# A change to a kernel

A Trainium2 kernel in Tile. Each change is traced through the code before it is run; then its result is given, and at the end why.

## The inputs

From the reference program:

~~~python
D_MODEL = 1024
BATCH = 1
SEQ = 512
DEPTH = 1
D_MIX = D_MODEL
D_ATTN = D_MIX // 2
D_LRU = D_MIX - D_ATTN
HEAD_DIM = 64
N_ATTN_HEADS = D_ATTN // HEAD_DIM
N_LRU_BLOCKS = 8
LRU_BLOCK = D_LRU // N_LRU_BLOCKS
CONV_WIDTH = 4
RG_C = 8.0
MOBA_BLOCK = 256
MOBA_TOPK = 3
Q_CHUNK = 32
D_IN = 4 * D_ATTN + 2 * D_LRU
EPS = 1e-6
kernel_name = "hybrid_moba_rglru_adaln"
_drawn_inputs = setup_inputs
def setup_inputs(seed: int = 0) -> dict:
    key = jax.random.key(seed)
    ks = jax.random.split(key, 20)
    f32 = jnp.float32
    L = DEPTH
    nrm = lambda k, shape, s: jax.random.normal(k, shape, f32) * s
    u = jax.random.uniform(ks[13], (L, D_LRU), f32, 0.9, 0.999)
    a0 = u ** (1.0 / RG_C)
    return {
        "x": jax.random.normal(ks[0], (BATCH, SEQ, D_MODEL), f32),
        "c": jax.random.normal(ks[1], (BATCH, D_MODEL), f32),
        "norm_w": 1.0 + nrm(ks[2], (L, D_MODEL), 0.05),
        "ada_w": nrm(ks[3], (L, D_MODEL, 3 * D_MODEL), D_MODEL ** -0.5),
        "ada_b": nrm(ks[4], (L, 3 * D_MODEL), 0.01),
        "w_in": nrm(ks[5], (L, D_MODEL, D_IN), D_MODEL ** -0.5),
        "conv_w": nrm(ks[6], (L, CONV_WIDTH, D_LRU), CONV_WIDTH ** -0.5),
        "conv_b": nrm(ks[7], (L, D_LRU), 0.01),
        "rg_a_w": nrm(ks[8], (L, N_LRU_BLOCKS, LRU_BLOCK, LRU_BLOCK), LRU_BLOCK ** -0.5),
        "rg_a_b": nrm(ks[9], (L, D_LRU), 0.01),
        "rg_x_w": nrm(ks[10], (L, N_LRU_BLOCKS, LRU_BLOCK, LRU_BLOCK), LRU_BLOCK ** -0.5),
        "rg_x_b": nrm(ks[11], (L, D_LRU), 0.01),
        "rg_lambda": jnp.log(a0) - jnp.log1p(-a0),
        "attn_out_norm_w": 1.0 + nrm(ks[14], (L, D_ATTN), 0.05),
        "lru_out_norm_w": 1.0 + nrm(ks[15], (L, D_LRU), 0.05),
        "w_out": nrm(ks[16], (L, D_MIX, D_MODEL), D_MIX ** -0.5),
        "final_norm_w": 1.0 + nrm(ks[17], (D_MODEL,), 0.05),
    }
def setup_inputs(seed=0):
    import zlib
    import numpy as np
    out = dict(_drawn_inputs(seed))
    spreads = {}
    factors = {'ada_b': 4.631,
     'conv_b': 8.0,
     'rg_a_b': 59.939,
     'rg_x_b': 23.333,
     'attn_out_norm_w': 3.379,
     'lru_out_norm_w': 3.894}
    for name, (base, spread) in spreads.items():
        noise = np.random.default_rng([zlib.crc32(name.encode()), seed]).standard_normal(out[name].shape)
        drawn = base * np.exp(spread * noise) if base else spread * noise
        out[name] = __import__('jax').numpy.asarray(drawn.astype(out[name].dtype))
    for name, factor in factors.items():
        out[name] = (out[name] * factor).astype(out[name].dtype)
    return out
~~~

## The kernel

This version passes the check below.

~~~python
from contextlib import ExitStack
import numpy as np
import concourse.bass as bass
import concourse.tile as tile
from concourse import mybir
from concourse._compat import with_exitstack
from concourse.masks import make_identity
F32 = mybir.dt.float32
F32R = mybir.dt.float32r
AF = mybir.ActivationFunctionType
OP = mybir.AluOpType
AX = mybir.AxisListType
P = 128
S = 512
D = 1024
KT = D // P
NT = S // P
HD = 64
EPS = 1e-6
NEG = -3e38
FIRST = [8, 9, 10, 11, 0, 4, 16]
REST = [17, 18, 19, 1, 5, 12, 20, 21, 13, 22, 23, 2, 6, 14, 3, 7, 15]
_V = [("c", 8), ("nw", 8), ("bsh", 8), ("bsc", 8), ("cw", 16), ("cb", 4), ("ba", 4), ("bx", 4),
      ("lam", 4), ("wa", 4), ("wl", 4)]
VOFF, NV = {}, 0
for _n, _w in _V:
    VOFF[_n] = (NV, NV + _w)
    NV += _w
@with_exitstack
def hybrid_kernel(ctx, tc, x, vecs, ada_ss, ada_g, bgate, w1, wt, gw, w_out, fnw, out):
    nc = tc.nc
    V, A, G, T = nc.vector, nc.scalar, nc.gpsimd, nc.tensor
    nosync = mybir.DependencyInfo(mybir.DependencyClass.NoSync, mybir.DependencyReason.DATA)
    cp = ctx.enter_context(tc.tile_pool(name="cp", bufs=1))
    sb = ctx.enter_context(tc.tile_pool(name="sb", bufs=2))
    pp = ctx.enter_context(tc.tile_pool(name="pp", bufs=2, space=bass.MemoryType.PSUM))
    ph = ctx.enter_context(ExitStack())
    late = {"pool": ph.enter_context(tc.tile_pool(name="first", bufs=2))}
    LATE = ("ada", "p0", "p1", "p2", "p3", "zs", "t0h", "t0l", "t1h", "t1l", "t2h", "t2l", "t3")
    BUFS = {"raw": 3, "wh": 3, "wl": 3, "ada": 7, "h": 8, "qk": 6, "zs": 2, "p0": 2, "p1": 2, "p2": 2, "p3": 2, "p8": 5, "junk": 1, "tmp": 4,
            "t0h": 2, "t0l": 2, "t1h": 2, "t1l": 2, "t2h": 2, "t2l": 2, "t3": 2}
    cnt = [0]
    def st(shape, tag, dt=F32):
        cnt[0] += 1
        return (late["pool"] if tag in LATE else sb).tile(shape, dt, tag=tag, bufs=BUFS[tag], name=f"{tag}_{cnt[0]}")
    def ps(tag, shape=(P, S)):
        cnt[0] += 1
        return pp.tile(list(shape), F32, tag=tag, bufs=2, name=f"ps_{tag}_{cnt[0]}")
    def const(shape, name, dt=F32):
        return cp.tile(shape, dt, tag=name, name=name)
    runs = {"set": None, "now": [], "before": []}
    def act(o, i, f, group=None, **kw):
        ins = A.activation(o, i, f, **kw)
        if group is not None:
            if runs["set"] != group:
                if runs["now"]:
                    runs["before"] = runs["now"]
                runs["set"], runs["now"] = group, []
            for b in runs["before"]:
                tc.add_manual_dep(ins.ins, b.ins.name, nosync, reason="activation table")
            runs["now"].append(ins)
        return ins
    def f32(ap):
        return ap.bitcast(F32)
    def sub_lo(eng, o, full, hi):
        eng.tensor_tensor(o, full, f32(hi), op=OP.subtract)
    vec = const([P, NV], "vec")
    nc.sync.dma_start(vec, vecs)
    def vc(name, i=None, n=1):
        a, b = VOFF[name]
        return vec[:, a:b] if i is None else vec[:, a + i:a + i + n]
    ident = const([P, P], "ident")
    make_identity(nc, ident)
    ones = const([P, P], "ones")
    G.memset(ones, 1.0)
    eps = const([P, 1], "eps")
    G.memset(eps, EPS)
    mhalf = const([P, NT], "mhalf")
    G.memset(mhalf, -0.5)
    DW = 512
    dist = const([P, DW], "dist")
    G.iota(dist, pattern=[[8, DW]], base=-8 * 384, channel_multiplier=-8, allow_small_or_imprecise_dtypes=True)
    G.affine_select(dist, dist, pattern=[[-1, DW]], base=384, channel_multiplier=1,
                    compare_op=OP.is_ge, fill=NEG)
    sc = const([P, KT], "sc")
    act(sc, vc("c"), AF.Sigmoid, "sigmoid")
    V.tensor_tensor(sc, sc, vc("c"), op=OP.mult)
    mb = const([P, KT, 2], "mb")
    V.tensor_copy(mb[:, :, 0], vc("bsh"))
    V.scalar_tensor_tensor(mb[:, :, 1], vc("bsc"), 1.0, vc("nw"), op0=OP.add, op1=OP.mult)
    whalf = const([P, 2, 4], "whalf")
    V.tensor_scalar(whalf[:, 0], vc("wa"), 0.5, None, op0=OP.mult)
    V.tensor_scalar(whalf[:, 1], vc("wl"), 0.5, None, op0=OP.mult)
    ada_t = {}
    def load_ada(j):
        ada_t[j] = []
        for h in range(2):
            t = st([P, 4, 2 * P], "ada")
            nc.sync.dma_start(t, ada_ss[j, h])
            ada_t[j].append(t)
    w1raw = {}
    def load_w1(k):
        w1raw[k] = st([P, 7 * P], "raw")
        nc.sync.dma_start(w1raw[k], w1[k])
    xs = []
    for t in range(NT):
        xt = st([P, D], "qk")
        nc.sync.dma_start(xt, x[t * P:(t + 1) * P])
        xs.append(xt)
    load_ada(0)
    load_w1(0)
    load_ada(1)
    load_w1(1)
    load_ada(2)
    load_w1(2)
    xT = [st([P, 4, S], "p8") for _ in range(2)]
    ss = const([P, NT], "ss")
    act(ss[:, 0:1], eps, AF.Sqrt, "sqrt")
    warm = ps("pt", (P, NT, P))
    for i in range(32):
        T.transpose(warm[:, i % NT], ident, ident)
    for t in range(NT):
        junk = st([P, D], "wl")
        act(junk, xs[t], AF.Square, accum_out=ss[:, t:t + 1])
        act(ss[:, t:t + 1], ss[:, t:t + 1], AF.Sqrt, "sqrt", scale=1.0 / D, bias=eps)
        V.reciprocal(ss[:, t:t + 1], ss[:, t:t + 1])
        V.tensor_scalar(xs[t], xs[t], ss[:, t:t + 1], None, op0=OP.mult)
        for h in range(2):
            b = ps(("acc", "pv", "s", "pt")[t], (P, 4, P))
            for i in range(4):
                T.transpose(b[:, i], xs[t][:, (4 * h + i) * P:(4 * h + i + 1) * P], ident)
            dst = xT[h][:, :, t * P:(t + 1) * P]
            if h == 0:
                act(dst, b, AF.Copy)
            else:
                V.tensor_copy(dst, b)
    hh, hl = {}, {}
    hiT = [st([P, 2, S], "h", F32R) for _ in range(4)]
    loT = [st([P, 2, S], "h", F32R) for _ in range(4)]
    AB = const([P, KT, 2], "AB")
    pv4 = [ps("acc"), ps("acc"), ps("pv"), ps("pv")]
    pq0, pk0, pxl0 = ps("s"), ps("s"), ps("pt")
    def modulate(j):
        acc = st([P, 2, 2 * P], "tmp")
        for k in range(KT):
            src = ada_t[j][k // 4][:, k % 4]
            o = acc[:, k % 2]
            if k < 2:
                V.tensor_scalar(o, src, sc[:, k:k + 1], None, op0=OP.mult)
            else:
                V.scalar_tensor_tensor(o, src, sc[:, k:k + 1], o, op0=OP.mult, op1=OP.add)
        pa = ps("pt", (P, 2, 2, P))
        for i in range(2):
            for k in range(2):
                T.transpose(pa[:, i, k], acc[:, k, i * P:(i + 1) * P], ident)
        mod = AB[:, j]
        junk = st([P, 2, P], "junk")
        act(junk, pa[:, 0], AF.Copy, accum_out=mod[:, 0:1])
        act(junk, pa[:, 1], AF.Identity, scale=vc("nw", j), accum_out=mod[:, 1:2])
        V.tensor_tensor(mod, mod, mb[:, j], op=OP.add)
        hf = st([P, S], "tmp")
        act(hf, xT[j // 4][:, j % 4], AF.Identity, scale=mod[:, 1:2], bias=mod[:, 0:1])
        hh[j], hl[j] = hiT[j // 2][:, j % 2], loT[j // 2][:, j % 2]
        act(hh[j], hf, AF.Copy)
        sub_lo(V, hl[j], hf, hh[j])
    def first(j):
        wh = st([P, 7 * P], "wh", F32R)
        wl = st([P, 7 * P], "wl", F32R)
        act(wh, w1raw[j], AF.Copy)
        sub_lo(G, wl, w1raw[j], wh)
        for a_, b_ in ((hh, wh), (hl, wh), (hh, wl)):
            s0 = j == 0 and b_ is wh and a_ is hh
            s1_ = j == KT - 1 and b_ is wl
            for n, pt_ in enumerate((pq0, pk0, pxl0)):
                T.matmul(pt_, b_[:, (4 + n) * P:(5 + n) * P], a_[j], start=s0, stop=s1_)
            for t in range(NT):
                T.matmul(pv4[t], a_[j][:, t * P:(t + 1) * P], b_[:, :4 * P], start=s0, stop=s1_)
    modulate(0)
    for j in range(KT):
        if 2 <= j < KT - 1:
            load_ada(j + 1)
            load_w1(j + 1)
        if j + 1 < KT:
            modulate(j + 1)
        first(j)
    lam = vc("lam")
    sp = const([P, 8, 4], "sp")
    ab, m, e, d2, s1, s2, pol, csp = (sp[:, i] for i in range(8))
    V.scalar_tensor_tensor(ab, lam, -1.0, lam, op0=OP.mult, op1=OP.max)
    tc.keep_in_program_order(act(e, ab, AF.Exp, "exp", scale=-1.0))
    V.tensor_scalar(m, lam, -1.0, 0.0, op0=OP.mult, op1=OP.max)
    V.tensor_scalar(d2, e, 2.0, None, op0=OP.add)
    V.reciprocal(d2, d2)
    V.tensor_tensor(s1, e, d2, op=OP.mult)
    V.tensor_tensor(s2, s1, s1, op=OP.mult)
    V.tensor_scalar(pol, s2, 2.0 / 15, 2.0 / 13, op0=OP.mult, op1=OP.add)
    for n in (11, 9, 7, 5, 3, 1):
        V.tensor_tensor(pol, pol, s2, op=OP.mult)
        V.tensor_scalar(pol, pol, 2.0 / n, None, op0=OP.add)
    V.tensor_tensor(pol, pol, s1, op=OP.mult)
    V.tensor_tensor(csp, m, pol, op=OP.add)
    V.tensor_scalar(csp, csp, 8.0, None, op0=OP.mult)
    nsp = const([P, 2, 4], "nsp")
    V.tensor_scalar(nsp[:, 0], csp, -1.0, None, op0=OP.mult)
    V.tensor_scalar(nsp[:, 1], csp, -2.0, None, op0=OP.mult)
    ph.close()
    late["pool"] = ctx.enter_context(tc.tile_pool(name="later", bufs=2))
    chunks = {}
    def load_chunk(i):
        r = st([P, KT, P], "raw")
        nc.sync.dma_start(r, wt[i])
        h_ = st([P, KT, P], "wh", F32R)
        l_ = st([P, KT, P], "wl", F32R)
        act(h_, r, AF.Copy)
        sub_lo(V if i % 2 else G, l_, r, h_)
        chunks[i] = (h_, l_)
    nxt = [0]
    def ahead(i):
        while nxt[0] < len(REST) and nxt[0] <= i:
            load_chunk(nxt[0])
            nxt[0] += 1
    def project(n, tag="acc"):
        i = REST.index(n)
        ahead(i + 2)
        h_, l_ = chunks.pop(i)
        o = ps(tag)
        for k in range(KT):
            T.matmul(o, h_[:, k], hh[k], start=k == 0, stop=False)
            T.matmul(o, h_[:, k], hl[k], start=False, stop=False)
            T.matmul(o, l_[:, k], hh[k], start=False, stop=k == KT - 1)
        return o
    vh = [const([P, S], f"vh{t}", F32R) for t in range(3)]
    vl = [const([P, S], f"vl{t}", F32R) for t in range(3)]
    v3 = const([P, S], "v3")
    lsum = const([P, 8, NT], "lsum")
    mneg = const([P, 8, NT], "mneg")
    def evac_v():
        for t in range(3):
            act(vh[t], pv4[t], AF.Copy)
            sub_lo(V, vl[t], pv4[t], vh[t])
        act(v3, pv4[3], AF.Copy)
    def evac_qk(p, pq, pk):
        q = st([P, 2, S], "qk", F32R)
        k1 = st([P, 2, S], "qk", F32R)
        k2 = st([P, 2, S], "qk", F32R)
        r = (slice(0, HD), slice(HD, P))
        for i in range(2):
            sl = 2.0 ** (2 * p + i + 1)
            act(q[r[i], i], pq[r[i]], AF.Copy, scale=sl)
            V.scalar_tensor_tensor(q[r[1 - i], i], pq[r[i]], sl, f32(q[r[i], i]), op0=OP.mult, op1=OP.subtract)
        for i in range(2):
            act(k1[r[i], i], pk[r[i]], AF.Copy)
            V.tensor_tensor(k1[r[1 - i], i], pk[r[i]], f32(k1[r[i], i]), op=OP.subtract)
        for i in range(2):
            act(k2[r[1 - i], i], pk[r[i]], AF.Copy)
            V.tensor_tensor(k2[r[i], i], pk[r[i]], f32(k1[r[i], i]), op=OP.subtract)
        return q, k1, k2
    def head_scores(hd, qk):
        p, i = divmod(hd, 2)
        q, k1, k2 = qk
        slope = 2.0 ** -(hd + 1)
        res = []
        for t in range(NT):
            w = (t + 1) * P
            wm = max(w, 2 * P)
            b = ps("s")
            T.matmul(b[:, :wm], q[:, i, t * P:(t + 1) * P], k1[:, i, :wm], start=True, stop=False)
            T.matmul(b[:, :wm], q[:, i, t * P:(t + 1) * P], k2[:, i, :wm], start=False, stop=True)
            pr = st([P, w], f"p{t}")
            V.tensor_tensor_reduce(pr[:, :w], b[:, :w], dist[:, 384 - t * P:384 - t * P + w], scale=-slope / 8,
                                   scalar=3.4e38, op0=OP.add, op1=OP.min, accum_out=mneg[:, hd, t:t + 1])
            act(pr[:, :w], pr[:, :w], AF.Exp, "exp", scale=-1.0, bias=mneg[:, hd, t:t + 1],
                accum_out=lsum[:, hd, t:t + 1])
            V.reciprocal(lsum[:, hd, t:t + 1], lsum[:, hd, t:t + 1])
            G.tensor_scalar(pr[:, :w], pr[:, :w], lsum[:, hd, t:t + 1], 1.0, op0=OP.mult, op1=OP.mult)
            res.append(pr)
        return res
    def head_out(hd, pr):
        p = hd // 2
        pt = []
        for kt in range(NT):
            w = S - kt * P
            b = ps("pt")
            for t in range(kt, NT):
                T.transpose(b[:, (t - kt) * P:(t - kt + 1) * P], pr[t][:, kt * P:(kt + 1) * P], ident)
            if kt < 3:
                h_ = st([P, w], f"t{kt}h", F32R)
                l_ = st([P, w], f"t{kt}l", F32R)
                act(h_, b[:, :w], AF.Copy)
                sub_lo(V, l_, b[:, :w], h_)
                pt.append((h_, l_))
            else:
                f_ = st([P, w], "t3")
                V.tensor_copy(f_, b[:, :w])
                pt.append(f_)
        o = ps("pv")
        vs = slice(p * P, (p + 1) * P)
        for kt in range(3):
            h_, l_ = pt[kt]
            T.matmul(o[:, kt * P:], vh[kt][:, vs], h_, start=kt == 0, stop=False)
            T.matmul(o[:, kt * P:], vh[kt][:, vs], l_, start=False, stop=False)
            T.matmul(o[:, kt * P:], vl[kt][:, vs], h_, start=False, stop=False)
        T.matmul(o[:, 3 * P:], v3[:, vs], pt[3], start=False, stop=True)
        return o
    def gate_z(o, pz):
        t = st([P, S], "tmp")
        act(t, pz, AF.Tanh, "exp", scale=0.5)
        V.scalar_tensor_tensor(o, t, 1.0, pz, op0=OP.add, op1=OP.mult)
    def lru_in(i, pxl, xc):
        act(xc[:, i], pxl, AF.Identity, scale=vc("cw", 12 + i), bias=vc("cb", i))
        for d in range(1, 4):
            V.scalar_tensor_tensor(xc[:, i, d:], pxl[:, :S - d], vc("cw", (3 - d) * 4 + i), xc[:, i, d:],
                                   op0=OP.mult, op1=OP.add)
    def lru_gates(i, xc, r, g):
        xh = st([P, S], "tmp", F32R)
        xl = st([P, S], "tmp", F32R)
        act(xh, xc[:, i], AF.Copy)
        sub_lo(V, xl, xc[:, i], xh)
        for n, (o, bias) in enumerate(((r, "ba"), (g, "bx"))):
            b = ps("acc")
            T.matmul(b, wbh[:, 4 * n + i], xh, start=True, stop=False)
            T.matmul(b, wbh[:, 4 * n + i], xl, start=False, stop=False)
            T.matmul(b, wbl[:, 4 * n + i], xh, start=False, stop=True)
            act(o[:, i], b, AF.Sigmoid, "sigmoid", bias=vc(bias, i))
    wbd = st([P, 8, P], "raw")
    G.memset(wbd, 0.0)
    for g in range(2):
        for h in range(2):
            nc.sync.dma_start(wbd[h * HD:(h + 1) * HD, 4 * g:4 * g + 4, h * HD:(h + 1) * HD], gw[g, h])
    wbh = st([P, 8, P], "wh", F32R)
    wbl = st([P, 8, P], "wl", F32R)
    ahead(1)
    evac_v()
    qk0 = evac_qk(0, pq0, pk0)
    xc = st([P, 4, S], "p8")
    r_ = st([P, 4, S], "p8")
    g_ = st([P, 4, S], "p8")
    lru_in(0, pxl0, xc)
    act(wbh, wbd, AF.Copy)
    sub_lo(G, wbl, wbd, wbh)
    lru_gates(0, xc, r_, g_)
    for i in range(1, 4):
        lru_in(i, project(16 + i), xc)
        lru_gates(i, xc, r_, g_)
    th = st([P, 4, S], "p8")
    a_ = st([P, 4, S], "p8")
    for i in range(4):
        act(th[:, i], r_[:, i], AF.Tanh, "sigmoid", scale=csp[:, i:i + 1])
    for i in range(4):
        act(a_[:, i], r_[:, i], AF.Exp, "exp", scale=nsp[:, 0, i:i + 1])
        act(r_[:, i], r_[:, i], AF.Exp, "exp", scale=nsp[:, 1, i:i + 1])
        V.scalar_tensor_tensor(th[:, i], r_[:, i], 1.0, th[:, i], op0=OP.add, op1=OP.mult)
        G.tensor_tensor(g_[:, i], g_[:, i], xc[:, i], op=OP.mult)
    for i in range(4):
        act(th[:, i], th[:, i], AF.Sqrt, "sqrt")
        G.tensor_tensor(g_[:, i], g_[:, i], th[:, i], op=OP.mult)
        V.tensor_tensor_scan(g_[:, i], a_[:, i], g_[:, i], initial=0.0, op0=OP.mult, op1=OP.add)
    yl = g_
    pr0 = [head_scores(i, qk0) for i in range(2)]
    gi = const([P, D], "gi")
    G.memset(gi, 0.0)
    nc.sync.dma_start(gi[0:1], bgate)
    for k in range(KT):
        t = st([P, D], "raw")
        nc.sync.dma_start(t, ada_g[k * P:(k + 1) * P])
        V.scalar_tensor_tensor(gi, t, sc[:, k:k + 1], gi, op0=OP.mult, op1=OP.add)
    def attend(hd, pr, zs, yzf, sq):
        p, i = divmod(hd, 2)
        r = slice(i * HD, (i + 1) * HD)
        o = head_out(hd, pr)
        V.scalar_tensor_tensor(yzf[r], zs[r], whalf[r, 0, p:p + 1], o[r], op0=OP.mult, op1=OP.mult)
        act(sq[r], o[r], AF.Square)
    stat = const([P, 2, S], "stat")
    yz = {}
    def pair(p, qk, pr, filler):
        zs = st([P, S], "zs")
        gate_z(zs, project(12 + p))
        if pr is None:
            pr = [head_scores(2 * p + i, qk) for i in range(2)]
        filler()
        yzf = st([P, S], "tmp")
        sq = stat[:, 0] if p == 0 else st([P, S], "tmp")
        for i in range(2):
            attend(2 * p + i, pr[i], zs, yzf, sq)
        act(yz["ah"][:, p], yzf, AF.Copy)
        sub_lo(V, yz["al"][:, p], yzf, yz["ah"][:, p])
        if p:
            G.tensor_tensor(stat[:, 0], stat[:, 0], sq, op=OP.add)
    def lru_out(i):
        zs = st([P, S], "tmp")
        gate_z(zs, project(20 + i))
        sq = stat[:, 1] if i == 0 else st([P, S], "tmp")
        act(sq, yl[:, i], AF.Square)
        if i:
            G.tensor_tensor(stat[:, 1], stat[:, 1], sq, op=OP.add)
        V.scalar_tensor_tensor(zs, zs, whalf[:, 1, i:i + 1], yl[:, i], op0=OP.mult, op1=OP.mult)
        act(yz["lh"][:, i], zs, AF.Copy)
        sub_lo(V, yz["ll"][:, i], zs, yz["lh"][:, i])
    rs = const([P, 2, NT], "rs")
    def row_stat(i):
        b = ps("pt", (P, NT, P))
        for t in range(NT):
            T.transpose(b[:, t], stat[:, i, t * P:(t + 1) * P], ident)
        V.tensor_reduce(rs[:, i], b, axis=AX.X, op=OP.add)
        V.tensor_scalar(rs[:, i], rs[:, i], 1.0 / S, EPS, op0=OP.mult, op1=OP.add)
        G.tensor_tensor(rs[:, i], rs[:, i], mhalf, op=OP.pow)
    yz["lh"] = st([P, 4, S], "p8", F32R)
    yz["ll"] = st([P, 4, S], "p8", F32R)
    qk = {}
    def next_qk(p):
        pq = project(p)
        pk = project(4 + p)
        qk[p] = evac_qk(p, pq, pk)
    next_qk(1)
    yz["ah"] = st([P, 4, S], "p8", F32R)
    yz["al"] = st([P, 4, S], "p8", F32R)
    pair(0, qk0, pr0, lambda: None)
    lru_out(0)
    lru_out(1)
    def f1():
        lru_out(2)
        lru_out(3)
        next_qk(2)
    pair(1, qk[1], None, f1)
    pair(2, qk[2], None, lambda: next_qk(3))
    gb = const([P, D], "gb")
    def gate_bcast():
        for n in range(2):
            b = ps("acc")
            T.matmul(b, ones, gi[:, n * S:(n + 1) * S], start=True, stop=True)
            V.tensor_copy(gb[:, n * S:(n + 1) * S], b)
    gate_bcast()
    woh, wol = {}, {}
    where = {4: ("ada", "ada"), 5: ("wh", "wl"), 6: ("wh", "wl"), 7: ("wh", "wl"),
             0: ("h", "h"), 1: ("h", "h"), 2: ("h", "h"), 3: ("h", "h")}
    def load_wo(c):
        r = st([P, D], "raw")
        nc.sync.dma_start(r, w_out[c * P:(c + 1) * P])
        G.tensor_tensor(r, r, gb, op=OP.mult)
        if c == 4:
            w2 = st([P, 2, D], "p8", F32R)
            woh[c], wol[c] = w2[:, 0], w2[:, 1]
        else:
            woh[c] = st([P, D], where[c][0], F32R)
            wol[c] = st([P, D], where[c][1], F32R)
        act(woh[c], r, AF.Copy)
        sub_lo(V, wol[c], r, woh[c])
    xo = []
    def fl():
        for c in (4, 5, 6, 7):
            load_wo(c)
    pair(3, qk[3], None, lambda: None)
    fl()
    row_stat(1)
    for c in range(4):
        load_wo(c)
    fw = st([P, D], "raw")
    nc.sync.dma_start(fw, fnw.to_broadcast([P, D]))
    for t in range(NT):
        xt = st([P, D], "qk")
        nc.sync.dma_start(xt, x[t * P:(t + 1) * P])
        xo.append(xt)
    row_stat(0)
    def outproj(b, yh, yl_, c0, t, n):
        ts_, ns = slice(t * P, (t + 1) * P), slice(n * S, (n + 1) * S)
        for i in range(4):
            c = c0 + i
            T.matmul(b, yh[:, i, ts_], woh[c][:, ns], start=i == 0, stop=False)
            T.matmul(b, yl_[:, i, ts_], woh[c][:, ns], start=False, stop=False)
            T.matmul(b, yh[:, i, ts_], wol[c][:, ns], start=False, stop=i == 3)
    fs = const([P, NT, 2], "fs")
    for t in range(NT):
        for n in range(2):
            ns = slice(n * S, (n + 1) * S)
            b = ps("acc")
            outproj(b, yz["lh"], yz["ll"], 4, t, n)
            V.scalar_tensor_tensor(xo[t][:, ns], b, rs[:, 1, t:t + 1], xo[t][:, ns], op0=OP.mult, op1=OP.add)
    for t in range(NT):
        for n in range(2):
            ns = slice(n * S, (n + 1) * S)
            b = ps("s" if n else "pv")
            outproj(b, yz["ah"], yz["al"], 0, t, n)
            V.scalar_tensor_tensor(xo[t][:, ns], b, rs[:, 0, t:t + 1], xo[t][:, ns], op0=OP.mult, op1=OP.add)
            junk = st([P, S], "tmp")
            act(junk, xo[t][:, ns], AF.Square, accum_out=fs[:, t, n:n + 1])
        f = fs[:, t, 0:1]
        V.tensor_tensor(f, f, fs[:, t, 1:2], op=OP.add)
        act(f, f, AF.Sqrt, "sqrt", scale=1.0 / D, bias=eps)
        V.reciprocal(f, f)
        for n in range(2):
            ns = slice(n * S, (n + 1) * S)
            V.scalar_tensor_tensor(xo[t][:, ns], xo[t][:, ns], f, fw[:, ns], op0=OP.mult, op1=OP.mult)
            nc.sync.dma_start(out[t * P:(t + 1) * P, ns], xo[t][:, ns])
TC = {"schedule_with_timeline_sim": True}
def _layout(i):
    g = {k: np.asarray(v) for k, v in i.items()}
    def cols(a):
        return a.reshape(-1, P).T
    ada = g["ada_w"][0]
    w = g["w_in"][0].reshape(KT, P, 24, P)
    parts = {
        "c": cols(g["c"][0]), "nw": cols(g["norm_w"][0]), "bsh": cols(g["ada_b"][0, :D]),
        "bsc": cols(g["ada_b"][0, D:2 * D]), "cw": cols(g["conv_w"][0]), "cb": cols(g["conv_b"][0]),
        "ba": cols(g["rg_a_b"][0]), "bx": cols(g["rg_x_b"][0]), "lam": cols(g["rg_lambda"][0]),
        "wa": cols(g["attn_out_norm_w"][0]), "wl": cols(g["lru_out_norm_w"][0]),
    }
    gates = np.stack([g["rg_a_w"][0], g["rg_x_w"][0]]).reshape(2, 4, 2, HD, HD)
    a = {
        "x": g["x"][0],
        "vecs": np.concatenate([parts[n] for n, _ in _V], axis=1),
        "ada_ss": ada[:, :2 * D].reshape(2, 4, P, 2, KT, P).transpose(4, 0, 2, 1, 3, 5).reshape(KT, 2, P, 4, 2 * P),
        "ada_g": ada[:, 2 * D:],
        "bgate": g["ada_b"][:, 2 * D:],
        "w1": w[:, :, FIRST].reshape(KT, P, len(FIRST) * P),
        "wt": w[:, :, REST].transpose(2, 1, 0, 3),
        "gw": gates.transpose(0, 2, 3, 1, 4),
        "w_out": g["w_out"][0],
        "fnw": g["final_norm_w"].reshape(1, D),
    }
    return {k: np.ascontiguousarray(v) for k, v in a.items()}
def kernel(**inputs):
    import concourse.bacc as _bacc
    from concourse.bass_utils import run_bass_kernel_spmd as _run
    nc = _bacc.Bacc("TRN2", target_bir_lowering=False, num_devices=1)
    arrays, args = {}, []
    for name, a in _layout(inputs).items():
        arrays[f"in_{name}"] = a
        args.append(nc.dram_tensor(f"in_{name}", a.shape, mybir.dt.from_np(a.dtype), kind="ExternalInput").ap())
    o = nc.dram_tensor("out_y", (S, D), F32, kind="ExternalOutput").ap()
    with tile.TileContext(nc, **TC) as tc:
        hybrid_kernel(tc, *args, o)
    r = _run(nc, [arrays], core_ids=[0])
    return r.results[0]["out_y"].reshape(1, S, D)
~~~

## The check

Each version is built for the chip and then run in the instruction-level simulator with its race detector on. The run must end, and the outputs must be finite and agree with the reference within bounds. A version can fail by a data race, a semaphore race, a deadlock, NaN or inf, wrong values, a read of memory that it has not written, or a refusal by the build. The simulator fills memory that was never written with NaN and refuses most reads of bytes that still belong to an earlier tile. Tile gives a tile its slot at its first write; tiles of one tag take their slots in the order in which the code first writes them, while other ready work may be reordered; a deadlock over slots is found when the kernel is built.

## Change 1, to the kernel above

~~~diff
--- before.py
+++ after.py
@@ -16,10 +16,14 @@
 KT = D // P
 NT = S // P
 HD = 64
+MANUAL = {mybir.EngineType.PE}
 EPS = 1e-6
 NEG = -3e38
 FIRST = [8, 9, 10, 11, 0, 4, 16]
-REST = [17, 18, 19, 1, 5, 12, 20, 21, 13, 22, 23, 2, 6, 14, 3, 7, 15]
+REST = [1, 5, 12, 17, 18, 13, 19, 2, 6, 20, 21, 14, 3, 7, 22, 23, 15]
+FS, FT = 1, 1
+FA = [7, 5, 5, 6, 6, 6, 4, 4]
+FC = [6, 6, 6, 6, 6, 6, 4, 0]
 _V = [("c", 8), ("nw", 8), ("bsh", 8), ("bsc", 8), ("cw", 16), ("cb", 4), ("ba", 4), ("bx", 4),
       ("lam", 4), ("wa", 4), ("wl", 4)]
 VOFF, NV = {}, 0
@@ -36,8 +40,8 @@
     pp = ctx.enter_context(tc.tile_pool(name="pp", bufs=2, space=bass.MemoryType.PSUM))
     ph = ctx.enter_context(ExitStack())
     late = {"pool": ph.enter_context(tc.tile_pool(name="first", bufs=2))}
-    LATE = ("ada", "p0", "p1", "p2", "p3", "zs", "t0h", "t0l", "t1h", "t1l", "t2h", "t2l", "t3")
-    BUFS = {"raw": 3, "wh": 3, "wl": 3, "ada": 7, "h": 8, "qk": 6, "zs": 2, "p0": 2, "p1": 2, "p2": 2, "p3": 2, "p8": 5, "junk": 1, "tmp": 4,
+    LATE = ("ada", "junk", "ag", "p0", "p1", "p2", "p3", "zs", "t0h", "t0l", "t1h", "t1l", "t2h", "t2l", "t3")
+    BUFS = {"raw": 3, "wh": 3, "wl": 3, "ada": 7, "h": 8, "qk": 6, "zs": 2, "p0": 2, "p1": 2, "p2": 2, "p3": 2, "p8": 5, "ag": 2, "junk": 1, "tmp": 4,
             "t0h": 2, "t0l": 2, "t1h": 2, "t1l": 2, "t2h": 2, "t2l": 2, "t3": 2}
     cnt = [0]
     def st(shape, tag, dt=F32):
@@ -64,6 +68,7 @@
         return ap.bitcast(F32)
     def sub_lo(eng, o, full, hi):
         eng.tensor_tensor(o, full, f32(hi), op=OP.subtract)
+    ctx.enter_context(tc.manual_schedule(engines=MANUAL))
     vec = const([P, NV], "vec")
     nc.sync.dma_start(vec, vecs)
     def vc(name, i=None, n=1):
@@ -140,7 +145,7 @@
     AB = const([P, KT, 2], "AB")
     pv4 = [ps("acc"), ps("acc"), ps("pv"), ps("pv")]
     pq0, pk0, pxl0 = ps("s"), ps("s"), ps("pt")
-    def modulate(j):
+    def chain(j):
         acc = st([P, 2, 2 * P], "tmp")
         for k in range(KT):
             src = ada_t[j][k // 4][:, k % 4]
@@ -149,6 +154,8 @@
                 V.tensor_scalar(o, src, sc[:, k:k + 1], None, op0=OP.mult)
             else:
                 V.scalar_tensor_tensor(o, src, sc[:, k:k + 1], o, op0=OP.mult, op1=OP.add)
+        return acc
+    def modulate(j, acc):
         pa = ps("pt", (P, 2, 2, P))
         for i in range(2):
             for k in range(2):
@@ -175,14 +182,21 @@
                 T.matmul(pt_, b_[:, (4 + n) * P:(5 + n) * P], a_[j], start=s0, stop=s1_)
             for t in range(NT):
                 T.matmul(pv4[t], a_[j][:, t * P:(t + 1) * P], b_[:, :4 * P], start=s0, stop=s1_)
-    modulate(0)
+            yield
+    acc = chain(0)
+    modulate(0, acc)
     for j in range(KT):
         if 2 <= j < KT - 1:
             load_ada(j + 1)
             load_w1(j + 1)
         if j + 1 < KT:
-            modulate(j + 1)
-        first(j)
+            acc = chain(j + 1)
+        steps = first(j)
+        next(steps)
+        next(steps)
+        if j + 1 < KT:
+            modulate(j + 1, acc)
+        next(steps)
     lam = vc("lam")
     sp = const([P, 8, 4], "sp")
     ab, m, e, d2, s1, s2, pol, csp = (sp[:, i] for i in range(8))
@@ -219,16 +233,32 @@
         while nxt[0] < len(REST) and nxt[0] <= i:
             load_chunk(nxt[0])
             nxt[0] += 1
-    def project(n, tag="acc"):
-        i = REST.index(n)
-        ahead(i + 2)
-        h_, l_ = chunks.pop(i)
-        o = ps(tag)
-        for k in range(KT):
-            T.matmul(o, h_[:, k], hh[k], start=k == 0, stop=False)
-            T.matmul(o, h_[:, k], hl[k], start=False, stop=False)
-            T.matmul(o, l_[:, k], hh[k], start=False, stop=k == KT - 1)
-        return o
+    queue = []
+    def fill(n):
+        while n > 0 and queue:
+            name, gen = queue[0]
+            try:
+                next(gen)
+                n -= 1
+            except StopIteration:
+                queue.pop(0)
+    def need(name):
+        while any(q[0] == name for q in queue):
+            fill(1)
+    def project(n, done, tag="acc"):
+        def gen():
+            i = REST.index(n)
+            ahead(i + 2)
+            h_, l_ = chunks.pop(i)
+            o = ps(tag)
+            for k in range(KT):
+                T.matmul(o, h_[:, k], hh[k], start=k == 0, stop=False)
+                T.matmul(o, h_[:, k], hl[k], start=False, stop=False)
+                T.matmul(o, l_[:, k], hh[k], start=False, stop=k == KT - 1)
+                if k == KT - 1:
+                    done(o)
+                yield
+        queue.append((n, gen()))
     vh = [const([P, S], f"vh{t}", F32R) for t in range(3)]
     vl = [const([P, S], f"vl{t}", F32R) for t in range(3)]
     v3 = const([P, S], "v3")
@@ -239,27 +269,31 @@
             act(vh[t], pv4[t], AF.Copy)
             sub_lo(V, vl[t], pv4[t], vh[t])
         act(v3, pv4[3], AF.Copy)
-    def evac_qk(p, pq, pk):
+    qk = {}
+    half = (slice(0, HD), slice(HD, P))
+    def evac_q(p, pq):
         q = st([P, 2, S], "qk", F32R)
+        for i, r in enumerate(half):
+            sl = 2.0 ** (2 * p + i + 1)
+            act(q[r, i], pq[r], AF.Copy, scale=sl)
+            V.scalar_tensor_tensor(q[half[1 - i], i], pq[r], sl, f32(q[r, i]), op0=OP.mult, op1=OP.subtract)
+        qk[p] = [q]
+    def evac_k(p, pk):
         k1 = st([P, 2, S], "qk", F32R)
         k2 = st([P, 2, S], "qk", F32R)
-        r = (slice(0, HD), slice(HD, P))
-        for i in range(2):
-            sl = 2.0 ** (2 * p + i + 1)
-            act(q[r[i], i], pq[r[i]], AF.Copy, scale=sl)
-            V.scalar_tensor_tensor(q[r[1 - i], i], pq[r[i]], sl, f32(q[r[i], i]), op0=OP.mult, op1=OP.subtract)
-        for i in range(2):
-            act(k1[r[i], i], pk[r[i]], AF.Copy)
-            V.tensor_tensor(k1[r[1 - i], i], pk[r[i]], f32(k1[r[i], i]), op=OP.subtract)
-        for i in range(2):
-            act(k2[r[1 - i], i], pk[r[i]], AF.Copy)
-            V.tensor_tensor(k2[r[i], i], pk[r[i]], f32(k1[r[i], i]), op=OP.subtract)
-        return q, k1, k2
-    def head_scores(hd, qk):
+        for i, r in enumerate(half):
+            act(k1[r, i], pk[r], AF.Copy)
+            V.tensor_tensor(k1[half[1 - i], i], pk[r], f32(k1[r, i]), op=OP.subtract)
+        for i, r in enumerate(half):
+            act(k2[half[1 - i], i], pk[r], AF.Copy)
+            V.tensor_tensor(k2[r, i], pk[r], f32(k1[r, i]), op=OP.subtract)
+        qk[p] += [k1, k2]
+    prob = {}
+    def scores(hd):
         p, i = divmod(hd, 2)
-        q, k1, k2 = qk
+        q, k1, k2 = qk[p]
         slope = 2.0 ** -(hd + 1)
-        res = []
+        prob[hd] = []
         for t in range(NT):
             w = (t + 1) * P
             wm = max(w, 2 * P)
@@ -267,135 +301,139 @@
             T.matmul(b[:, :wm], q[:, i, t * P:(t + 1) * P], k1[:, i, :wm], start=True, stop=False)
             T.matmul(b[:, :wm], q[:, i, t * P:(t + 1) * P], k2[:, i, :wm], start=False, stop=True)
             pr = st([P, w], f"p{t}")
-            V.tensor_tensor_reduce(pr[:, :w], b[:, :w], dist[:, 384 - t * P:384 - t * P + w], scale=-slope / 8,
-                                   scalar=3.4e38, op0=OP.add, op1=OP.min, accum_out=mneg[:, hd, t:t + 1])
-            act(pr[:, :w], pr[:, :w], AF.Exp, "exp", scale=-1.0, bias=mneg[:, hd, t:t + 1],
-                accum_out=lsum[:, hd, t:t + 1])
-            V.reciprocal(lsum[:, hd, t:t + 1], lsum[:, hd, t:t + 1])
-            G.tensor_scalar(pr[:, :w], pr[:, :w], lsum[:, hd, t:t + 1], 1.0, op0=OP.mult, op1=OP.mult)
-            res.append(pr)
-        return res
-    def head_out(hd, pr):
+            mn, ls = mneg[:, hd, t:t + 1], lsum[:, hd, t:t + 1]
+            V.tensor_tensor_reduce(pr, b[:, :w], dist[:, 384 - t * P:384 - t * P + w], scale=-slope / 8,
+                                   scalar=3.4e38, op0=OP.add, op1=OP.min, accum_out=mn)
+            act(pr, pr, AF.Exp, "exp", scale=-1.0, bias=mn, accum_out=ls)
+            V.reciprocal(ls, ls)
+            G.tensor_scalar(pr, pr, ls, 1.0, op0=OP.mult, op1=OP.mult)
+            prob[hd].append(pr)
+            fill(FS)
+    def attend(hd):
         p = hd // 2
+        pr = prob.pop(hd)
         pt = []
+        b = None
         for kt in range(NT):
             w = S - kt * P
-            b = ps("pt")
+            if kt < 3:
+                b = ps("pt")
+                c0 = 0
+            else:
+                c0 = 2 * P
             for t in range(kt, NT):
-                T.transpose(b[:, (t - kt) * P:(t - kt + 1) * P], pr[t][:, kt * P:(kt + 1) * P], ident)
+                T.transpose(b[:, c0 + (t - kt) * P:c0 + (t - kt + 1) * P], pr[t][:, kt * P:(kt + 1) * P], ident)
+            bb = b[:, c0:c0 + w]
             if kt < 3:
                 h_ = st([P, w], f"t{kt}h", F32R)
                 l_ = st([P, w], f"t{kt}l", F32R)
-                act(h_, b[:, :w], AF.Copy)
-                sub_lo(V, l_, b[:, :w], h_)
+                act(h_, bb, AF.Copy)
+                sub_lo(V, l_, bb, h_)
                 pt.append((h_, l_))
             else:
                 f_ = st([P, w], "t3")
-                V.tensor_copy(f_, b[:, :w])
+                V.tensor_copy(f_, bb)
                 pt.append(f_)
+            if kt != 2:
+                fill(FT)
         o = ps("pv")
         vs = slice(p * P, (p + 1) * P)
         for kt in range(3):
             h_, l_ = pt[kt]
             T.matmul(o[:, kt * P:], vh[kt][:, vs], h_, start=kt == 0, stop=False)
+            T.matmul(o[:, kt * P:], vl[kt][:, vs], h_, start=False, stop=False)
             T.matmul(o[:, kt * P:], vh[kt][:, vs], l_, start=False, stop=False)
-            T.matmul(o[:, kt * P:], vl[kt][:, vs], h_, start=False, stop=False)
         T.matmul(o[:, 3 * P:], v3[:, vs], pt[3], start=False, stop=True)
         return o
     def gate_z(o, pz):
         t = st([P, S], "tmp")
         act(t, pz, AF.Tanh, "exp", scale=0.5)
         V.scalar_tensor_tensor(o, t, 1.0, pz, op0=OP.add, op1=OP.mult)
-    def lru_in(i, pxl, xc):
+    def lru_in(i, pxl):
         act(xc[:, i], pxl, AF.Identity, scale=vc("cw", 12 + i), bias=vc("cb", i))
         for d in range(1, 4):
             V.scalar_tensor_tensor(xc[:, i, d:], pxl[:, :S - d], vc("cw", (3 - d) * 4 + i), xc[:, i, d:],
                                    op0=OP.mult, op1=OP.add)
-    def lru_gates(i, xc, r, g):
-        xh = st([P, S], "tmp", F32R)
-        xl = st([P, S], "tmp", F32R)
-        act(xh, xc[:, i], AF.Copy)
-        sub_lo(V, xl, xc[:, i], xh)
-        for n, (o, bias) in enumerate(((r, "ba"), (g, "bx"))):
-            b = ps("acc")
-            T.matmul(b, wbh[:, 4 * n + i], xh, start=True, stop=False)
-            T.matmul(b, wbh[:, 4 * n + i], xl, start=False, stop=False)
-            T.matmul(b, wbl[:, 4 * n + i], xh, start=False, stop=True)
-            act(o[:, i], b, AF.Sigmoid, "sigmoid", bias=vc(bias, i))
-    wbd = st([P, 8, P], "raw")
-    G.memset(wbd, 0.0)
-    for g in range(2):
-        for h in range(2):
-            nc.sync.dma_start(wbd[h * HD:(h + 1) * HD, 4 * g:4 * g + 4, h * HD:(h + 1) * HD], gw[g, h])
-    wbh = st([P, 8, P], "wh", F32R)
-    wbl = st([P, 8, P], "wl", F32R)
-    ahead(1)
-    evac_v()
-    qk0 = evac_qk(0, pq0, pk0)
-    xc = st([P, 4, S], "p8")
-    r_ = st([P, 4, S], "p8")
-    g_ = st([P, 4, S], "p8")
-    lru_in(0, pxl0, xc)
-    act(wbh, wbd, AF.Copy)
-    sub_lo(G, wbl, wbd, wbh)
-    lru_gates(0, xc, r_, g_)
-    for i in range(1, 4):
-        lru_in(i, project(16 + i), xc)
-        lru_gates(i, xc, r_, g_)
-    th = st([P, 4, S], "p8")
-    a_ = st([P, 4, S], "p8")
-    for i in range(4):
-        act(th[:, i], r_[:, i], AF.Tanh, "sigmoid", scale=csp[:, i:i + 1])
-    for i in range(4):
-        act(a_[:, i], r_[:, i], AF.Exp, "exp", scale=nsp[:, 0, i:i + 1])
-        act(r_[:, i], r_[:, i], AF.Exp, "exp", scale=nsp[:, 1, i:i + 1])
-        V.scalar_tensor_tensor(th[:, i], r_[:, i], 1.0, th[:, i], op0=OP.add, op1=OP.mult)
-        G.tensor_tensor(g_[:, i], g_[:, i], xc[:, i], op=OP.mult)
-    for i in range(4):
-        act(th[:, i], th[:, i], AF.Sqrt, "sqrt")
-        G.tensor_tensor(g_[:, i], g_[:, i], th[:, i], op=OP.mult)
-        V.tensor_tensor_scan(g_[:, i], a_[:, i], g_[:, i], initial=0.0, op0=OP.mult, op1=OP.add)
-    yl = g_
-    pr0 = [head_scores(i, qk0) for i in range(2)]
-    gi = const([P, D], "gi")
-    G.memset(gi, 0.0)
-    nc.sync.dma_start(gi[0:1], bgate)
-    for k in range(KT):
-        t = st([P, D], "raw")
-        nc.sync.dma_start(t, ada_g[k * P:(k + 1) * P])
-        V.scalar_tensor_tensor(gi, t, sc[:, k:k + 1], gi, op0=OP.mult, op1=OP.add)
-    def attend(hd, pr, zs, yzf, sq):
+    def lru_gates():
+        wbd = st([P, 8, P], "raw")
+        G.memset(wbd, 0.0)
+        for g in range(2):
+            for h in range(2):
+                nc.sync.dma_start(wbd[half[h], 4 * g:4 * g + 4, half[h]], gw[g, h])
+        wbh = st([P, 8, P], "wh", F32R)
+        wbl = st([P, 8, P], "wl", F32R)
+        act(wbh, wbd, AF.Copy)
+        sub_lo(G, wbl, wbd, wbh)
+        for i in range(4):
+            xh = st([P, S], "tmp", F32R)
+            xl = st([P, S], "tmp", F32R)
+            act(xh, xc[:, i], AF.Copy)
+            sub_lo(V, xl, xc[:, i], xh)
+            for n, (o, bias) in enumerate(((lr, "ba"), (lg, "bx"))):
+                b = ps("pv")
+                T.matmul(b, wbh[:, 4 * n + i], xh, start=True, stop=False)
+                T.matmul(b, wbl[:, 4 * n + i], xh, start=False, stop=False)
+                T.matmul(b, wbh[:, 4 * n + i], xl, start=False, stop=True)
+                act(o[:, i], b, AF.Sigmoid, "sigmoid", bias=vc(bias, i))
+        for i in range(4):
+            G.tensor_tensor(lg[:, i], lg[:, i], xc[:, i], op=OP.mult)
+        la = st([P, 4, S], "p8")
+        for i in range(4):
+            th = st([P, S], "tmp")
+            act(th, lr[:, i], AF.Tanh, "exp", scale=csp[:, i:i + 1])
+            act(la[:, i], lr[:, i], AF.Exp, "exp", scale=nsp[:, 0, i:i + 1])
+            act(lr[:, i], lr[:, i], AF.Exp, "exp", scale=nsp[:, 1, i:i + 1])
+            V.scalar_tensor_tensor(lr[:, i], lr[:, i], 1.0, th, op0=OP.add, op1=OP.mult)
+        return la
+    def lru_scan(la):
+        for i in range(4):
+            act(lr[:, i], lr[:, i], AF.Sqrt, "sqrt")
+            G.tensor_tensor(lg[:, i], lg[:, i], lr[:, i], op=OP.mult)
+            V.tensor_tensor_scan(lg[:, i], la[:, i], lg[:, i], initial=0.0, op0=OP.mult, op1=OP.add)
+    def gate_chain():
+        G.memset(gb, 0.0)
+        nc.sync.dma_start(gb[0:1], bgate)
+        for k in range(KT):
+            t = st([P, D], "ag")
+            nc.sync.dma_start(t, ada_g[k * P:(k + 1) * P])
+            V.scalar_tensor_tensor(gb, t, sc[:, k:k + 1], gb, op0=OP.mult, op1=OP.add)
+    def gate_bcast():
+        for n in range(2):
+            b = ps("pv")
+            T.matmul(b, ones, gb[:, n * S:(n + 1) * S], start=True, stop=True)
+            V.tensor_copy(gb[:, n * S:(n + 1) * S], b)
+    stat = const([P, 2, S], "stat")
+    zs = {}
+    yz = {}
+    part = {}
+    def z_attn(p, pz):
+        zs[p] = st([P, S], "zs")
+        gate_z(zs[p], pz)
+    def head(hd):
         p, i = divmod(hd, 2)
-        r = slice(i * HD, (i + 1) * HD)
-        o = head_out(hd, pr)
-        V.scalar_tensor_tensor(yzf[r], zs[r], whalf[r, 0, p:p + 1], o[r], op0=OP.mult, op1=OP.mult)
+        need(12 + p)
+        o = attend(hd)
+        if i == 0:
+            part[p] = (st([P, S], "tmp"), stat[:, 0] if p == 0 else st([P, S], "tmp"))
+        yzf, sq = part[p]
+        r = half[i]
+        V.scalar_tensor_tensor(yzf[r], zs[p][r], whalf[r, 0, p:p + 1], o[r], op0=OP.mult, op1=OP.mult)
         act(sq[r], o[r], AF.Square)
-    stat = const([P, 2, S], "stat")
-    yz = {}
-    def pair(p, qk, pr, filler):
-        zs = st([P, S], "zs")
-        gate_z(zs, project(12 + p))
-        if pr is None:
-            pr = [head_scores(2 * p + i, qk) for i in range(2)]
-        filler()
-        yzf = st([P, S], "tmp")
-        sq = stat[:, 0] if p == 0 else st([P, S], "tmp")
-        for i in range(2):
-            attend(2 * p + i, pr[i], zs, yzf, sq)
-        act(yz["ah"][:, p], yzf, AF.Copy)
-        sub_lo(V, yz["al"][:, p], yzf, yz["ah"][:, p])
-        if p:
-            G.tensor_tensor(stat[:, 0], stat[:, 0], sq, op=OP.add)
-    def lru_out(i):
-        zs = st([P, S], "tmp")
-        gate_z(zs, project(20 + i))
+        if i == 1:
+            act(yz["ah"][:, p], yzf, AF.Copy)
+            sub_lo(V, yz["al"][:, p], yzf, yz["ah"][:, p])
+            if p:
+                G.tensor_tensor(stat[:, 0], stat[:, 0], sq, op=OP.add)
+    def lru_out(i, pz):
+        z = st([P, S], "tmp")
+        gate_z(z, pz)
         sq = stat[:, 1] if i == 0 else st([P, S], "tmp")
-        act(sq, yl[:, i], AF.Square)
+        act(sq, lg[:, i], AF.Square)
         if i:
             G.tensor_tensor(stat[:, 1], stat[:, 1], sq, op=OP.add)
-        V.scalar_tensor_tensor(zs, zs, whalf[:, 1, i:i + 1], yl[:, i], op0=OP.mult, op1=OP.mult)
-        act(yz["lh"][:, i], zs, AF.Copy)
-        sub_lo(V, yz["ll"][:, i], zs, yz["lh"][:, i])
+        V.scalar_tensor_tensor(z, z, whalf[:, 1, i:i + 1], lg[:, i], op0=OP.mult, op1=OP.mult)
+        act(yz["lh"][:, i], z, AF.Copy)
+        sub_lo(V, yz["ll"][:, i], z, yz["lh"][:, i])
     rs = const([P, 2, NT], "rs")
     def row_stat(i):
         b = ps("pt", (P, NT, P))
@@ -404,35 +442,7 @@
         V.tensor_reduce(rs[:, i], b, axis=AX.X, op=OP.add)
         V.tensor_scalar(rs[:, i], rs[:, i], 1.0 / S, EPS, op0=OP.mult, op1=OP.add)
         G.tensor_tensor(rs[:, i], rs[:, i], mhalf, op=OP.pow)
-    yz["lh"] = st([P, 4, S], "p8", F32R)
-    yz["ll"] = st([P, 4, S], "p8", F32R)
-    qk = {}
-    def next_qk(p):
-        pq = project(p)
-        pk = project(4 + p)
-        qk[p] = evac_qk(p, pq, pk)
-    next_qk(1)
-    yz["ah"] = st([P, 4, S], "p8", F32R)
-    yz["al"] = st([P, 4, S], "p8", F32R)
-    pair(0, qk0, pr0, lambda: None)
-    lru_out(0)
-    lru_out(1)
-    def f1():
-        lru_out(2)
-        lru_out(3)
-        next_qk(2)
-    pair(1, qk[1], None, f1)
-    pair(2, qk[2], None, lambda: next_qk(3))
-    gb = const([P, D], "gb")
-    def gate_bcast():
-        for n in range(2):
-            b = ps("acc")
-            T.matmul(b, ones, gi[:, n * S:(n + 1) * S], start=True, stop=True)
-            V.tensor_copy(gb[:, n * S:(n + 1) * S], b)
-    gate_bcast()
     woh, wol = {}, {}
-    where = {4: ("ada", "ada"), 5: ("wh", "wl"), 6: ("wh", "wl"), 7: ("wh", "wl"),
-             0: ("h", "h"), 1: ("h", "h"), 2: ("h", "h"), 3: ("h", "h")}
     def load_wo(c):
         r = st([P, D], "raw")
         nc.sync.dma_start(r, w_out[c * P:(c + 1) * P])
@@ -441,45 +451,108 @@
             w2 = st([P, 2, D], "p8", F32R)
             woh[c], wol[c] = w2[:, 0], w2[:, 1]
         else:
-            woh[c] = st([P, D], where[c][0], F32R)
-            wol[c] = st([P, D], where[c][1], F32R)
+            woh[c] = st([P, D], "wh" if c > 4 else "h", F32R)
+            wol[c] = st([P, D], "wl" if c > 4 else "h", F32R)
         act(woh[c], r, AF.Copy)
         sub_lo(V, wol[c], r, woh[c])
     xo = []
-    def fl():
-        for c in (4, 5, 6, 7):
-            load_wo(c)
-    pair(3, qk[3], None, lambda: None)
-    fl()
-    row_stat(1)
-    for c in range(4):
-        load_wo(c)
-    fw = st([P, D], "raw")
-    nc.sync.dma_start(fw, fnw.to_broadcast([P, D]))
-    for t in range(NT):
-        xt = st([P, D], "qk")
-        nc.sync.dma_start(xt, x[t * P:(t + 1) * P])
-        xo.append(xt)
-    row_stat(0)
-    def outproj(b, yh, yl_, c0, t, n):
+    def out_steps(b, yh, yl_, c0, t, n):
         ts_, ns = slice(t * P, (t + 1) * P), slice(n * S, (n + 1) * S)
         for i in range(4):
             c = c0 + i
             T.matmul(b, yh[:, i, ts_], woh[c][:, ns], start=i == 0, stop=False)
             T.matmul(b, yl_[:, i, ts_], woh[c][:, ns], start=False, stop=False)
             T.matmul(b, yh[:, i, ts_], wol[c][:, ns], start=False, stop=i == 3)
+            yield
+    def out_lru(t, n):
+        def gen():
+            ns = slice(n * S, (n + 1) * S)
+            b = ps("acc")
+            for i, _ in enumerate(out_steps(b, yz["lh"], yz["ll"], 4, t, n)):
+                if i == 3:
+                    V.scalar_tensor_tensor(xo[t][:, ns], b, rs[:, 1, t:t + 1], xo[t][:, ns], op0=OP.mult, op1=OP.add)
+                yield
+        queue.append((("o", t, n), gen()))
+    gb = const([P, D], "gb")
+    xc = st([P, 4, S], "p8")
+    evac_q(0, pq0)
+    evac_k(0, pk0)
+    ahead(1)
+    project(1, lambda o: evac_q(1, o), "pt")
+    project(5, lambda o: evac_k(1, o))
+    project(12, lambda o: z_attn(0, o))
+    for i in (1, 2):
+        project(16 + i, lambda o, i=i: lru_in(i, o))
+    project(13, lambda o: z_attn(1, o))
+    project(19, lambda o: lru_in(3, o))
+    project(2, lambda o: evac_q(2, o))
+    project(6, lambda o: evac_k(2, o))
+    for i in (0, 1):
+        project(20 + i, lambda o, i=i: lru_out(i, o))
+    project(14, lambda o: z_attn(2, o))
+    project(3, lambda o: evac_q(3, o))
+    project(7, lambda o: evac_k(3, o))
+    for i in (2, 3):
+        project(20 + i, lambda o, i=i: lru_out(i, o))
+    project(15, lambda o: z_attn(3, o))
+    evac_v()
+    lru_in(0, pxl0)
+    fill(6)
+    scores(0)
+    la = None
+    for hd in range(8):
+        if hd < 7:
+            q = (hd + 1) // 2
+            if q:
+                need(q)
+                need(4 + q)
+            scores(hd + 1)
+        if hd == 0:
+            gate_chain()
+        if hd == 1:
+            yz["ah"] = st([P, 4, S], "p8", F32R)
+            yz["al"] = st([P, 4, S], "p8", F32R)
+        if hd == 2:
+            need(19)
+            gate_bcast()
+            lr = st([P, 4, S], "p8")
+            lg = st([P, 4, S], "p8")
+            la = lru_gates()
+        if hd == 3:
+            lru_scan(la)
+            yz["lh"] = st([P, 4, S], "p8", F32R)
+            yz["ll"] = st([P, 4, S], "p8", F32R)
+        if hd == 5:
+            need(15)
+            for c in (4, 5, 6, 7):
+                load_wo(c)
+            for t in range(NT):
+                xt = st([P, D], "qk")
+                nc.sync.dma_start(xt, x[t * P:(t + 1) * P])
+                xo.append(xt)
+            row_stat(1)
+            for c in range(4):
+                load_wo(c)
+            for t in range(NT):
+                for n in range(2):
+                    out_lru(t, n)
+        fill(FA[hd])
+        head(hd)
+        fill(FC[hd])
+    fw = st([P, D], "raw")
+    nc.sync.dma_start(fw, fnw.to_broadcast([P, D]))
+    fill(1000)
     fs = const([P, NT, 2], "fs")
+    first_out = True
     for t in range(NT):
         for n in range(2):
             ns = slice(n * S, (n + 1) * S)
-            b = ps("acc")
-            outproj(b, yz["lh"], yz["ll"], 4, t, n)
-            V.scalar_tensor_tensor(xo[t][:, ns], b, rs[:, 1, t:t + 1], xo[t][:, ns], op0=OP.mult, op1=OP.add)
-    for t in range(NT):
-        for n in range(2):
-            ns = slice(n * S, (n + 1) * S)
-            b = ps("s" if n else "pv")
-            outproj(b, yz["ah"], yz["al"], 0, t, n)
+            b = ps(("s", "pv")[n])
+            for _ in out_steps(b, yz["ah"], yz["al"], 0, t, n):
+                pass
+            if first_out:
+                row_stat(0)
+                first_out = False
             V.scalar_tensor_tensor(xo[t][:, ns], b, rs[:, 0, t:t + 1], xo[t][:, ns], op0=OP.mult, op1=OP.add)
             junk = st([P, S], "tmp")
             act(junk, xo[t][:, ns], AF.Square, accum_out=fs[:, t, n:n + 1])
~~~

### Trace

1. Hunks in order.
   - Constants: `MANUAL = {PE}`, a new `REST` order, and fill counts `FS`, `FT`, `FA`, `FC`.
   - Pools: `junk` moves to the late pool and `ag` (2 x 4 KiB) is new.
   - `tc.manual_schedule(engines=MANUAL)` is entered.
   - `modulate` splits into `chain` and `modulate`; `first` becomes a generator.
   - `project` becomes a queued generator, driven by `fill` and `need`.
   - `evac_qk` splits; `scores` and `attend` call `fill`; `attend` packs kt=3 into the kt=2 bank at column 256.
   - `lru_gates` now allocates `wbd`, `wbh`, `wbl` itself, and uses bank tag `pv`.
   - `gi` is dropped and `gb` does its work.
   - The main loop, `out_lru` and the tail are rewritten.

2. Does SBUF still fit? In bytes per partition:
   - cp: 288+512+512+2048+12288+2048+4096+4096, plus 768 of small tiles padded to 32 B, is 26656.
   - sb: raw, wh and wl 36864, h 32768, qk 24576, p8 40960, tmp 8192, is 143360.
   - Late pool: p0..p3 10240, zs 4096, t0 8192, t1 6144, t2 4096, t3 1024, ag 8192, is 41984.
   - The total is 212000. The Trainium skill gives about 208 KiB usable after the descriptor scratch, 212992 B. It fits by about 800 B, a margin that is thin but positive.

3. First phase with PE in program order. `pt` writes go: pa0, then `pxl0` (first step of `first(0)`), then pa1 after two steps. `pxl0` keeps one slot and the pa tiles share the other, each released by the two ACT reads in `modulate`. `modulate(j+1)` sits before the third step of `first(j)`, and its transposes need only `acc` from `chain`, which needs only DMA and `sc`. `acc` and `hf` alternate over four `tmp` slots. No PE wait points forward here.

4. Queue positions. Each project yields 8 times and calls `done` at its last step, so ends are 1:8, 5:16, 12:24, 17:32, 18:40, 13:48, 19:56, 2:64, 6:72, 20:80, 21:88, 14:96, 3:104, 7:112, 22:120, 23:128, 15:136. Fills: `fill(6)` 6; `scores(0)` 10; `scores(1)` 14; `fill(FA[0])` 21. `need(12)` then steps to 24; one more `fill(1)` catches `StopIteration`, pops, and, since n is still 1, runs a step of 17: 25. `attend(0)` fills at kt 0, 1 and 3: 28; `fill(6)`: 34.

5. hd=1: `scores(2)` 38, `fill(5)` 43, `head(1)` 46, `fill(6)` 52. Project 5 ended at 16, so `qk[1]` has three entries before `scores(2)` unpacks it. hd=2: `scores(3)` 56. `need(19)`: 19 has had its eighth step but is not popped, so `fill(1)` pops it and runs the first step of project 2: 57. All of `xc` is written in code order by then.

6. Are `lg` and `yz["lh"]` bound before `lru_out(0)` runs at step 80? From 57, hd=2 goes to 62, 65, 71. At hd=3 `need(6)` ends at 73 and `scores(4)` at 77; `lru_scan` and the `lh` allocation follow, then `fill(6)` reaches 83. Step 80 falls after them, so the names exist.

7. `p8`, five slots: xc, ah, al, lr, lg. `la` is the sixth and takes xc's slot; xc's last reads are the `G.tensor_tensor(lg..., xc...)` lines before it. `lh` and `ll` take the slots of lr and la after the scan. `w2` takes lg's, last read by `lru_out(3)`, emitted before `load_wo` by `need(15)`. No cycle there.

8. `wh`, three slots, at hd=2. Starting project 2 ran `ahead(i + 2)` with i=7, so chunks 7, 8 and 9 have been emitted, and each writes `h_` (`wh`) and `l_` (`wl`). Chunk 6 (project 19) frees its slot after step 56 and chunk 9 takes it. Slots now hold 7, 8 and 9. Next, `lru_gates` emits `wbh = st([P, 8, P], "wh", F32R)` with first write `act(wbh, wbd, AF.Copy)`. This is a fourth tile, first written after chunk 9 in code order.

9. Which slot can be freed for `wbh`? Chunk 7 is read by steps 57 to 64 of project 2; only 57 has been emitted. Chunks 8 and 9 are read at 65 to 72 and 73 to 80. All of steps 58 to 80 come later in code than the matmuls of `lru_gates`, `T.matmul(b, wbh[:, 4 * n + i], xh, ...)`.

10. Can PE run step 58 ahead of those matmuls? `manual_schedule(engines={PE})` has no printed body; its name and the interleaving written by hand say that PE issues in code order. The Trainium skill's TensorE page adds that matmuls start and complete in program order, with only weight loads pulled ahead, so the chip opens no way round an issued wait. Then the gate matmul waits for `wbh`, `wbh` waits for chunk 7's slot, chunk 7's release waits for step 64, and step 64 is queued behind the gate matmul. That is a cycle. `wbl` has the same one on `wl`.

11. Does the exact count matter? `need(19)` pops 19 and always spends its last unit inside the next project while the queue is not empty. Any other fill numbers that leave 19 queued give the same state. The cycle is independent of timing. In the earlier code `wbh` was written before `ahead(1)`'s later chunks could fill the slots, and PE could be reordered.

12. Remaining places. `qk`: three of four `xo` tiles fit beside pair 3, and the fourth waits for `scores(7)`, which needs no `xo[3]`; `out_lru(3, 0)` runs its steps 25 on, after it. `zs`: the third tile needs `head(1)` done, which is earlier. `load_wo` for 5 to 7 and 0 to 3 follows `need(15)`, with every chunk and `hh` use emitted. `gate_bcast` overwrites half n of `gb` only after the matmul reading that half. The kt=3 transpose at column 256 lies beside the 256 columns of kt=2, within one bank.

13. Weighing. The `wh`/`wl` cycle at hd=2 is certain if PE keeps code order, and it would be found when slots are assigned at build time. The thin space margin ranks below it, and every other place closed. The forecast is a deadlock; the only doubt is the unseen body of `manual_schedule`.

Verdict before the run: it deadlocks (chance of passing: 7 in 100).

### Result

The version deadlocked.

~~~text
DeadlockException: Deadlock detected!
Tile tmp_236_1278 (needed by I-1280, InstActivation from kernel.py::57) is waiting for a slot of tag 'tmp' of pool 'sb' (bufs=4); all of that tag's slots are held by tmp_228_1250, tmp_229_1251, tmp_232_1264, tmp_233_1265.
Tile wh_226_1246 (needed by I-1248, InstActivation from kernel.py::57) is waiting for a slot of tag 'wh' of pool 'sb' (bufs=3); all of that tag's slots are held by wh_189_1080, wh_206_1157, wh_218_1224.
Tile raw_285_1525 (needed by I-1526, InstDMACopy from kernel.py::225) is waiting for a slot of tag 'raw' of pool 'sb' (bufs=3); all of that tag's slots are held by raw_225_1240, raw_260_1384, raw_269_1440.
If the tiles on a line above must be live at the same time, raise bufs= for their tag or give some of them another tag.
  line 603, in kernel: with tile.TileContext(nc, **TC) as tc:
~~~

## Trying a fix

Steps 8 to 10 found it: `wh_226_1246` is `wbh`, and `wh_189_1080`, `wh_206_1157`, `wh_218_1224` are chunks 7, 8 and 9. The `raw` and `tmp` lines follow from it. `wbh` and `wbl` need slots outside the chunk rotation; `ag` has two of equal size.

~~~diff
--- before.py
+++ after.py
@@ -361,6 +361,6 @@
             for h in range(2):
                 nc.sync.dma_start(wbd[half[h], 4 * g:4 * g + 4, half[h]], gw[g, h])
-        wbh = st([P, 8, P], "wh", F32R)
-        wbl = st([P, 8, P], "wl", F32R)
+        wbh = st([P, 8, P], "ag", F32R)
+        wbl = st([P, 8, P], "ag", F32R)
         act(wbh, wbd, AF.Copy)
         sub_lo(G, wbl, wbd, wbh)
~~~

The `ag` tiles of `gate_chain` are emitted at hd=0 and are released by DVE reads that need no later PE step. `wbh` and `wbl` are 4096 B each, exactly the `ag` slot, so the space total stays. Chunks 7 to 9 then wait only for steps after the gates. Recounting `tmp` at `lru_out(2)` gives four live tiles at most, since `t` is free before `sq`. The risk left is a second fault hidden by this one. Chance of passing: 86 in 100.

The patched version passed the check.

The run confirms that moving both tiles to `ag` clears the deadlock, and the check finds no second fault; the patched version was not run on a chip. The patch cures the fault for the check and keeps the hand-written PE order. The first writes of `wbh` and `wbl` now wait for `gate_chain` to release its `ag` slots. Tag `qk` also has slots of 4096 B.

## Why change 1 failed

A tile deadlocks when every holder of its tag still has a use on an in-order engine that the code places after an instruction of that engine which needs the tile. The order comes from `manual_schedule(engines=MANUAL)` with PE in it; its body is not printed, and the result agrees. Before the change PE had no manual order, and `wbh` was written third, beside chunks 0 and 1.

On a chip. The build stops while the instructions are being ordered, so no program exists and nothing reaches a chip.

The trace in hindsight. The forecast of a deadlock was right. Steps 8 to 10 decided it, and the patched version bears them out. The step counts to 57 and the 212000-byte sum recount correctly. One statement in step 11 is false: it says that `wbh` was written "before `ahead(1)`'s later chunks could fill the slots". `ahead(1)` loads only chunks 0 and 1, and both are emitted before `act(wbh, wbd, AF.Copy)`, which takes the third slot. Step 10 rested on the unprinted body of `manual_schedule`; the result agrees with its reading. The `wl` cycle of step 10 is not named in the message.

To carry over. When an engine is put into code order by hand, check for each new tile whether every current holder of its tag still has a use on that engine which the code places after an instruction there that needs the new tile, directly or through other work. Uses of a holder on other engines, such as the `sub_lo` reads of the chunks, do not break the cycle. Count the prefetch that a helper such as `need` starts on its last unit.
